# A change to a kernel

A Trainium2 kernel in Tile. Each change is traced through the code before it is run; then its result is given, and at the end why.

## The inputs

From the reference program:

~~~python
D_MODEL = 1024
BATCH = 1
SEQ = 128
DEPTH = 2
DEC_BATCH = 1
DEC_SEQ = 128
PAST_LEN = 128
GRID_W = 64
N_BRANCH = 4
BRANCH_W = D_MODEL // N_BRANCH
CHUNK = 64
Q_BLOCK = 128
D_FF = 2816
N_MOD = 9
RMS_EPS = 1e-6
A_N = 64
A_HEADS = BRANCH_W // A_N
A_W = A_HEADS * A_N
A_LORA_W = 64
A_LORA_A = 64
A_LORA_G = 160
A_GN_EPS = 64e-5
A_SIZES = (A_W, A_W, A_W, A_LORA_W, A_LORA_W, A_LORA_A, A_LORA_A, A_LORA_G)
A_COLS = 3 * A_W + 2 * A_LORA_W + 2 * A_LORA_A + A_LORA_G
B_HEADS = 4
B_DK = BRANCH_W // (2 * B_HEADS)
B_DV = BRANCH_W // B_HEADS
B_LORA = 16
GLA_TAU = 16.0
B_QK = B_HEADS * B_DK
B_V = B_HEADS * B_DV
B_SIZES = (B_QK, B_QK, B_V, B_LORA, B_LORA, B_V)
B_COLS = 2 * B_QK + 2 * B_V + 2 * B_LORA
C_HEADS = 4
C_DK = BRANCH_W // C_HEADS
C_DV = BRANCH_W // C_HEADS
CONV_W = 3
C_QKV = C_HEADS * (2 * C_DK + C_DV)
C_V = C_HEADS * C_DV
C_SIZES = (C_QKV, C_V, C_HEADS, C_HEADS, C_HEADS, C_HEADS)
C_COLS = C_QKV + C_V + 4 * C_HEADS
D_HD = 64
~~~

The reference program's inputs, by name, type and shape:

~~~text
x_prompt: float32 [1, 128, 1024]
x_sample: float32 [1, 128, 1024]
c: float32 [1, 1024]
cache_attn_k: float32 [1, 2, 128, 2, 64]
cache_attn_v: float32 [1, 2, 128, 2, 64]
state_rwkv: float32 [1, 2, 2, 4, 64, 64]
state_gla: float32 [1, 2, 2, 4, 32, 64]
state_delta: float32 [1, 2, 2, 4, 64, 64]
c_ctx: float32 [1024]
norm_g: float32 [2, 3, 1024]
w_mod: float32 [2, 1024, 9216]
b_mod: float32 [2, 9216]
ffn_w_in: float32 [2, 2, 1024, 5632]
ffn_w_out: float32 [2, 2, 2816, 1024]
w_in: float32 [2, 1024, 7632]
rwkv_mu: float32 [2, 1184]
rwkv_w0: float32 [2, 2, 256]
rwkv_w_up: float32 [2, 2, 64, 256]
rwkv_a0: float32 [2, 2, 256]
rwkv_a_up: float32 [2, 2, 64, 256]
rwkv_g_up: float32 [2, 160, 256]
rwkv_k_k: float32 [2, 256]
rwkv_k_a: float32 [2, 256]
rwkv_r_k: float32 [2, 4, 64]
rwkv_ln_g: float32 [2, 256]
rwkv_ln_b: float32 [2, 256]
gla_alpha_up: float32 [2, 2, 16, 128]
gla_alpha_b: float32 [2, 2, 128]
gla_norm_g: float32 [2, 64]
delta_conv: float32 [2, 3, 768]
delta_a_log: float32 [2, 2, 4]
delta_dt_bias: float32 [2, 2, 4]
delta_norm_g: float32 [2, 64]
attn_q_norm: float32 [2, 64]
attn_k_norm: float32 [2, 64]
w_branch: float32 [2, 4, 256, 1024]
w_out: float32 [2, 1024, 1024]
final_norm_g: float32 [1024]
~~~

## The kernel

This version passes the check below. Parts that the changes do not touch are left out, as marked.

~~~python
from contextlib import ExitStack
import math
import ml_dtypes
import numpy as np
import concourse.bass as bass
from concourse import mybir
F32 = mybir.dt.float32
F32R = mybir.dt.float32r
BF16 = mybir.dt.bfloat16
AF = mybir.ActivationFunctionType
ALU = mybir.AluOpType
AX = mybir.AxisListType
PSUM = bass.MemoryType.PSUM
DRAM = bass.MemoryType.DRAM
DEPTH = 2
# ... lines 16 to 19 left out
RAW_BUFS, HI_BUFS = 3, 4
# ... lines 21 to 23 left out
def constants():
# ... lines 25 to 34 left out
    wg = []
    for d in range(2):
        cols = []
        for l in LVLS:
            blk = (t // (2 * l)) * (2 * l)
            up = (t % (2 * l)) >= l
# ... lines 41 to 47 left out
        wg.append(np.concatenate([suf] + cols + [inc], 1))
    si = np.arange(128)[:, None] % 32
    ti = np.arange(32)[None, :]
    ms = [2.0 * f(si == ti)]
    t16 = np.arange(16)[None, :]
    for d in range(2):
        for l in (16, 8, 4, 2, 1):
            tt = (t16 // l) * 2 * l + t16 % l + (l if d == 0 else 0)
            su = (si % (2 * l)) >= l
            ms.append(f((si // (2 * l) == tt // (2 * l)) & (su if d else ~su)))
    parts["gmask"] = np.concatenate(ms, 1)
    parts["hsel"] = f(s // 32 == np.arange(4)[None, :])
    ch = np.arange(128) % 64
    ax, half, fr = ch // 32, (ch // 16) % 2, ch % 16
    tok = np.arange(128)
    pos = np.where(ax[:, None] == 0, tok[None, :] // 64, tok[None, :] % 64).astype(np.float32)
    inv = (1.0 / (np.float32(10000.0) ** (np.arange(0, 32, 2, dtype=np.float32) / np.float32(32)))).astype(np.float32)
    ang = (pos * inv[fr][:, None]).astype(np.float32)
    parts["cos"] = f(np.cos(ang))
    parts["sin"] = f(np.sin(ang)) * np.where(half == 0, -1.0, 1.0).astype(np.float32)[:, None]
    parts["perm"] = f((s ^ 16) == t)
    off, o = {}, 0
    for k, v in parts.items():
        off[k] = (o, v.shape[1])
        o += v.shape[1]
    return (np.ascontiguousarray(np.concatenate(list(parts.values()), 1)), off,
            np.concatenate(wg, 1).astype(ml_dtypes.bfloat16))
CONSTS, COFF, CONSTB = constants()
class Net:
    def __init__(self, ctx, tc, ia, oa, dbg=None):
        self.tc, self.nc, self.ia, self.oa, self.dbg = tc, tc.nc, ia, oa, dbg or {}
        nc = self.nc
        E = ctx.enter_context
        self.cp = E(tc.tile_pool(name="cp", bufs=1))
        self.raw = E(tc.tile_pool(name="raw", bufs=RAW_BUFS))
        self.hl = E(tc.tile_pool(name="hl", bufs=HI_BUFS))
        self.hp = E(tc.tile_pool(name="hp", bufs=1))
        self.sm = E(tc.tile_pool(name="sm", bufs=2))
        self.ps = E(tc.tile_pool(name="ps", bufs=2, space=PSUM))
        self.pw = E(tc.tile_pool(name="pw", bufs=3, space=PSUM))
# ... lines 88 to 97 stand in the diff
        self.zb = self.cp.tile([1, 512], BF16, name="zb")
        nc.gpsimd.memset(self.zb, 0.0)
        self.cols = {}
    def col(self, v):
        if v not in self.cols:
            t = self.cp.tile([128, 1], F32, name=f"col{len(self.cols)}")
# ... lines 104 to 108 left out
    def wkt(self, name="wk"):
        return self.pw.tile([128, 512], F32, tag="wk", name=name)
    def act(self, out, in_, func, bias=0.0, scale=1.0, accum=None):
        kw = {} if accum is None else {"accum_out": accum}
        if isinstance(bias, float) and bias != 0.0:
            p0 = out.base_partition() if hasattr(out, "base_partition") else 0
            bias = self.col(bias)[p0:p0 + out.shape[0]]
        self.nc.scalar.activation(out, in_, func, bias=bias, scale=scale, **kw)
# ... lines 117 to 127 left out
    def tr(self, out, in_):
        p0 = in_.base_partition()
        n = in_.shape[0]
        self.nc.tensor.transpose(out, in_, self.ident[p0:p0 + n, p0:p0 + n])
    def split(self, hi, lo, src):
        self.act(hi, src, AF.Copy)
# ... lines 134 to 137 left out
    def wload(self, srcs, nk, nc_):
        raw = self.raw.tile([128, 1088], F32, tag="raw", name="raw")
        rv = raw[:, :nk * nc_].rearrange("p (k c) -> p k c", k=nk)
        for o, v in srcs:
            self.nc.sync.dma_start(out=rv[:, :, o:o + v.shape[2]], in_=v)
        def part(k0, n):
# ... lines 144 to 146 left out
            self.split(hi[:, :w], lo[:, :w], raw[:, k0 * nc_:k0 * nc_ + w])
            return [p[:, :w].rearrange("p (k c) -> p k c", k=n) for p in (hi, lo)]
        return part
    def gemm(self, out2, wview, nkc, xhi, xlo, step=4, ncol=256, segs=None):
        k0 = 0
        nm = (ncol + 127) // 128
        while k0 < nkc:
# ... lines 154 to 159 left out
            for kk in range(0, nk, 2):
                n2 = min(2, nk - kk)
                wh, wl = part(kk, n2)
                for m in range(nm):
                    o = out2[:, m * 256:(m + 1) * 256]
                    sl = slice(m * 128, (m + 1) * 128)
                    for k in range(n2):
                        kc = k0 + kk + k
                        self.mm(o, wh[:, k, sl], xhi[:, kc, :], start=(kc == 0 and m == 0), stop=False)
                        self.mm(o, wh[:, k, sl], xlo[:, kc, :], start=False, stop=False)
# ... lines 170 to 211 stand in the diff
            self.ts(d[:, 20:24], P[:, 10:14], 0.5, None, ALU.mult)
            self.ts(d[:, 24:26], P[:, 16:18], 0.5, None, ALU.mult)
# ... lines 214 to 230 stand in the diff
        nc.gpsimd.memset(self.cT, 0.0)
        self.act(self.cT[:, :, 0:2], self.G[:, 0:16].rearrange("p (s k) -> p k s", s=2), AF.Silu)
        self.mod = [self.cp.tile([128, 72, 2], F32, name=f"mod{l}") for l in range(DEPTH)]
    def mod_part(self, pool, l, q):
        nc = self.nc
        w = self.ia["w_mod"][l].rearrange("(k p) c -> p k c", p=128)
        na = 2 if q < 4 else 1
        acc = self.py.tile([128, 512], F32, tag="y", name="acc")
        for k in range(8):
            for a in range(na):
                raw = pool.tile([128, 1024], F32, tag="mraw", name="mraw", bufs=6)
                c0 = q * 2048 + a * 1024
                nc.sync.dma_start(out=raw[:, :1024], in_=w[:, k, c0:c0 + 1024])
                for j in range(4):
                    self.mm(acc[32 * j:32 * j + 32, 256 * a:256 * a + 256], self.cT[:, k, :],
                            raw[:, 256 * j:256 * j + 256], k == 0 and a == 0, k == 7 and a == na - 1)
                yield
        row = pool.tile([128, 512], F32, tag="mrow", name="modrow", bufs=2)
        nc.vector.tensor_copy(row[:, :256 * na], acc[:, :256 * na])
        p = self.py.tile([128, 512], F32, tag="y", name="acct")
        for c in range(2 * na):
            self.tr(p[:, c * 128:(c + 1) * 128], row[:, c * 128:(c + 1) * 128])
        for a in range(na):
            v = p[:, 256 * a:256 * a + 256].rearrange("p (c j e) -> p j c e", c=2, j=4)[:, :, :, 0:2]
            k0 = 16 * q + 8 * a
            b = self.bm[l][:, k0:k0 + 8].rearrange("p (j c) -> p j c", j=4).unsqueeze(3)
# ... lines 257 to 259 left out
    def fill(self, n):
        tc = self.tc
        tc.cur_priority += PRIO
        for _ in range(n):
# ... lines 264 to 266 left out
    def modcols(self, l, i):
        P, _ = self.P[l]
# ... lines 269 to 292 left out
    def adaln(self, l, i):
# ... lines 294 to 296 left out
        with self.tc.tile_pool(name="ad", bufs=1) as ap:
# ... lines 298 to 305 left out
    def ffn(self, l, w, i, parts):
# ... lines 307 to 312 left out
        with self.tc.tile_pool(name="zp", bufs=1) as zp:
# ... lines 314 to 339 left out
    def brow(self, pool, ap1, n, name, off=0, tile=None):
        if tile is None:
            tile = pool.tile([128, n], F32, name=name)
            off = 0
        self.nc.sync.dma_start(out=tile[:, off:off + n], in_=ap1.partition_broadcast(128))
        return tile
# ... lines 346 to 354 left out
    def t(self, tag, shape, dtype=F32, name=None, bufs=None):
        return self.mx.tile(shape, dtype, tag=tag, name=name or tag, bufs=bufs)
    def mixing(self, l):
# ... lines 358 to 360 left out
        with self.tc.tile_pool(name="mx", bufs=1) as mx:
# ... lines 362 to 381 left out
    def brow(self, tile, off, n, ap1):
        self.nc.sync.dma_start(out=tile[:, off:off + n], in_=ap1.partition_broadcast(128))
# ... lines 384 to 399 left out
    def proj_a(self, l):
        P, d = self.P[l]
# ... lines 402 to 416 left out
    def proj_c(self, l):
        P, _ = self.P[l]
# ... lines 419 to 443 left out
    def proj_t(self, l):
# ... lines 445 to 447 left out
        self.VD = self.t("VD", [128, 2, 128])
        self.SC = self.t("SC", [128, 2, 16])
        pt = [self.mmt("pT"), self.mmt("pT")]
        for k0 in range(0, 8, 2):
            part = self.wload([(0, w[:, k0:k0 + 2, B0 + 256:B0 + 512]), (256, w[:, k0:k0 + 2, D0 + 384:D0 + 512]),
                               (384, w[:, k0:k0 + 2, C0 + 1024:C0 + 1040])], 2, 400)
            for k in range(2):
                kc = k0 + k
                wh, wl = part(k, 1)
                for s in range(2):
                    o = pt[s][:, :400]
                    xh, xl = hhi[:, kc, s * 128:(s + 1) * 128], hlo[:, kc, s * 128:(s + 1) * 128]
                    self.mm(o, xh, wh[:, 0], start=(kc == 0), stop=False)
                    self.mm(o, xl, wh[:, 0], start=False, stop=False)
                    self.mm(o, xh, wl[:, 0], start=False, stop=(kc == 7))
        for s in range(2):
            self.act(self.VB[:, s], pt[s][:, 0:256], AF.Copy)
            nc.vector.tensor_copy(self.VD[:, s], pt[s][:, 256:384])
            nc.vector.tensor_copy(self.SC[:, s], pt[s][:, 384:400])
    def proj_b(self, l):
# ... lines 468 to 472 left out
        self.act(self.QB[:, 0], pv[:, 0], AF.Copy, scale=32 ** -0.5)
        self.act(self.QB[:, 1], pv[:, 1], AF.Copy)
        self.SRB = self.proj_gate(B0 + 544, "SRB")
    def proj_d(self, l):
        w, (hhi, hlo) = self.win, self.h
        self.QD = self.t("QD", [128, 2, 3, 128])
# ... lines 479 to 481 left out
        for s in range(2):
            self.act(self.QD[:, s, 0:2], pv[:, s], AF.Copy)
        p = self.mmt("pD")
        self.gemm(p, w[:, :, D0 + 256:D0 + 384], 8, hhi, hlo, ncol=128)
        self.act(self.QD[:, :, 2], p[:, :256].rearrange("p (s t) -> p s t", s=2), AF.Copy)
    def rwkv_front(self, l):
        nc, ia, C = self.nc, self.ia, self.C
        P, dv = self.P[l]
        PA = self.PA
        r, k, v = PA[:, 0:2], PA[:, 2:4], PA[:, 4:6]
# ... lines 492 to 513 stand in the diff
        for d in range(2):
            p = self.wkt()
            for s in range(2):
                self.mm(p[:, 256 * s:256 * s + 256], th[64 * d:64 * d + 64, s], wup[64 * d:64 * d + 64], True, True)
            self.tt(sg[:, :, 256 * d:256 * d + 256], p.rearrange("p (s c) -> p s c", s=2),
                    w0[:, 256 * d:256 * d + 256].unsqueeze(1).to_broadcast([128, 2, 256]), ALU.add)
# ... lines 520 to 522 left out
        for d in range(2):
            p = self.wkt()
            for c in range(2):
                self.mm(p[:, 256 * c:256 * c + 256], aup[64 * d:64 * d + 64, 128 * c:128 * c + 128],
# ... lines 527 to 533 left out
        for c in range(2):
            self.ts(krv[:, c], k[:, c], P[:, 14 + c:15 + c], None, ALU.mult)
# ... lines 536 to 542 left out
        self.VA = VA = self.t("VA", [128, 2, 256])
        p = self.wkt()
        for s in range(2):
            for c in range(2):
# ... lines 547 to 557 stand in the diff
        self.ts(sgd[0:32, 1], sgd[0:32, 1], 0.5, 0.5, ALU.mult, ALU.add)
        p = self.wkt()
        for c in range(2):
            o = p[:, 256 * c:256 * c + 256]
            self.mm(o, gup[:, 0, 128 * c:128 * c + 128], sgd[:, 0], True, False)
            self.mm(o, gup[0:32, 1, 128 * c:128 * c + 128], sgd[0:32, 1], False, True)
        self.gA = self.t("gA", [128, 512])
        self.act(self.gA, p, AF.Copy)
        self.SA = SA = self.t("S", [128, 4, 2, 4, 128], name="SA")
# ... lines 567 to 572 left out
        for d in range(2):
            wr = C["wr_f"] if d == 0 else C["wr_b"]
            masks = C["lt_le"] if d == 0 else C["gt_ge"]
            strict = masks[:, 0:128].unsqueeze(1).to_broadcast([128, 2, 128])
            incl = masks[:, 128:256].unsqueeze(1).to_broadcast([128, 2, 128])
# ... lines 578 to 580 left out
            em = self.t("em", [128, 2, 1], bufs=2)
            el = self.t("el", [128, 2, 1], bufs=2)
# ... lines 583 to 605 left out
            S0s = self.t("S0s", [128, 2, 128])
            self.tt(S0s, S0T[:, 2 * d:2 * d + 2], em.to_broadcast([128, 2, 128]), ALU.mult)
            for s in range(2):
                sd = 2 * s + d
                def prod(j, e):
                    p = self.wkt()
                    rows = slice(64 * e, 64 * e + 64)
# ... lines 613 to 658 left out
    def gather(self, S, sd, d):
# ... lines 660 to 662 left out
        for b in range(4):
            rows = slice(32 * b, 32 * b + 32)
# ... lines 665 to 670 left out
    def inverse(self, S):
        nc = self.nc
        d2 = self.dr.tile([4, 16, 32, 32], F32, tag="d2", name="d2")
        L = self.t("a4", [64, 32, 32], name="Lb")
        nc.sync.dma_start(out=L, in_=self.d1.rearrange("b y s t -> (b y) s t"))
        T = self.t("b4", [64, 32, 32], name="Tb")
        nc.gpsimd.memset(T, 0.0)
        nc.gpsimd.memset(T.rearrange("p a b -> p (a b)")[:, 0:1024:33], 1.0)
        for j in range(31):
# ... lines 680 to 682 left out
            a = L[:, j, j + 1:32].unsqueeze(1).to_broadcast([64, n, m])
            b = T[:, 0:n, j:j + 1].to_broadcast([64, n, m])
            self.tt(tv, a, b, ALU.mult)
            self.tt(T[:, 0:n, j + 1:32], T[:, 0:n, j + 1:32], tv, ALU.subtract)
        nc.sync.dma_start(out=d2.rearrange("b y s t -> (b y) s t"), in_=T)
        TA = self.t("TA", [128, 16, 32])
        for b in range(4):
            nc.sync.dma_start(out=TA[32 * b:32 * b + 32], in_=d2[b].rearrange("y s t -> s y t"))
        TB = self.t("GB", [128, 2, 4, 32], name="TB")
# ... lines 692 to 694 left out
    def solve(self, S, U, sd, d):
        flat = lambda r: U[r, sd].rearrange("p h v -> p (h v)")
        for n in range(4):
            i = n if d == 0 else 3 - n
            rows = slice(32 * i, 32 * i + 32)
            if d == 0 and n:
                p = self.wkt("sv")
                for h in range(4):
                    self.mm(p[rows, 64 * h:64 * h + 64], S[0:32 * i, sd, 0, h, 32 * i:32 * i + 32], U[0:32 * i, sd, h],
                            True, True)
                self.tt(flat(rows), flat(rows), p[rows, 0:256], ALU.subtract)
            p = self.wkt("sv")
            for h in range(4):
                T = self.TA[rows, 4 * sd + h] if d == 0 else self.TB[rows, sd // 2, h]
                self.mm(p[rows, 64 * h:64 * h + 64], T, U[rows, sd, h], True, True)
            self.act(flat(rows), p[rows, 0:256], AF.Copy)
            if d == 1 and i:
                left = slice(0, 32 * i)
                p = self.wkt("sv")
                for h in range(4):
# ... lines 715 to 725 stand in the diff
        UA, SA = self.UA, self.SA
        for s in range(2):
            for d in range(2):
                sd = 2 * s + d
# ... lines 730 to 732 left out
                if s == 0:
                    p = self.wkt()
                    for c in range(2):
                        o = p[:, 128 * c:128 * c + 128]
# ... lines 737 to 743 stand in the diff
        p = self.wkt()
        self.mm(p, C["bo"], y, True, True)
        self.stt(y, p, -1.0 / 64, y, ALU.mult, ALU.add)
        rs = self.t("rsn", [128, 512])
# ... lines 748 to 751 left out
        for c in range(2):
            self.ts(o[:, c], yv[:, c], P[:, 38 + c:39 + c], P[:, 40 + c:41 + c], ALU.mult, ALU.add)
# ... lines 754 to 756 left out
    def ymix(self, m, y):
        self.dump("y" + "ABCD"[m], y)
        hi = self.t("yhi", [128, 2, 256], F32R, bufs=2)
        lo = self.t("ylo", [128, 2, 256], F32R, bufs=2)
        self.split(hi, lo, y.rearrange("p c s t -> p c (s t)"))
        self.Y = getattr(self, "Y", {})
        self.Y[m] = (hi, lo)
    def delta_front(self, l):
        nc, ia, C = self.nc, self.ia, self.C
# ... lines 766 to 781 stand in the diff
        VC = big[:, 2048:2560].rearrange("p (s c) -> p s c", s=2)
        rs = self.t("c4", [128, 1024], name="rsC")
        self.headnorm(QC[:, 0:2].rearrange("p c s t -> p (c s t)"), rs[:, 0:512], 512, 1.0, 1e-6, post=math.log(0.125))
        self.headnorm(QC[:, 2:4].rearrange("p c s t -> p (c s t)"), rs[:, 512:1024], 512, 1.0, 1e-6)
# ... lines 786 to 790 left out
        for s in range(2):
            for c in range(2):
                o = s * 256 + c * 128
                self.tr(p[:, o:o + 128], QC[:, 4 + c, s])
        nc.vector.tensor_copy(VC, p.rearrange("p (s c) -> p s c", s=2))
        self.KT = self.t("S0s", [128, 256], name="KT")
        p = self.wkt()
        for c in range(2):
            self.tr(p[:, 128 * c:128 * c + 128], KQ[:, 0, c, 0])
# ... lines 800 to 804 left out
        self.act(ea, ab[:, 0:8], AF.Exp)
        gx = self.t("gx", [128, 2, 8])
        gl = self.t("gl", [128, 2, 8])
        self.tt(gx, self.SC[:, :, 8:16], ab[:, 8:16].unsqueeze(1).to_broadcast([128, 2, 8]), ALU.add)
# ... lines 809 to 812 left out
        self.stt(gl, gl, -1.0, ea.unsqueeze(1).to_broadcast([128, 2, 8]), ALU.mult, ALU.mult)
        self.wfin = w = self.t("wfin", [128, 8])
        p = self.wkt()
        self.mm(p[:, 0:4], C["gt_ge"][:, 0:128], gl[:, 0, 0:4], True, True)
        self.mm(p[:, 4:8], C["lt_le"][:, 0:128], gl[:, 0, 4:8], True, True)
# ... lines 818 to 838 left out
        for s in range(2):
            DM = []
            for d in range(2):
# ... lines 842 to 848 left out
                bm = self.t("w2", [128, 4, 128], name="bm")
                self.tt(bm, inc, be[:, s, 4 * d:4 * d + 4].unsqueeze(2).to_broadcast([128, 4, 128]), ALU.mult)
                self.tt(dm, dm, bm, ALU.mult)
                DM.append(dm)
            eh = lambda ap, e: ap.rearrange("p (c e) t -> p c e t", e=2)[:, :, e]
            for e in range(2):
                rows = slice(64 * e, 64 * e + 64)
                pg = self.wkt("pg")
                for c in range(2):
                    self.mm(pg[:, 256 * c:256 * c + 256], KQ[rows, s, c, 0], KQ[rows, s, c].rearrange("p j t -> p (j t)"),
# ... lines 859 to 865 left out
            for d in range(2):
# ... lines 867 to 869 left out
                else:
                    p = self.wkt()
                    for c in range(2):
                        self.mm(p[:, 128 * c:128 * c + 128], EK[:, d, c, 0], S0[:, d, c], True, True)
                        self.mm(self.yC[:, 256 + 128 * c:384 + 128 * c], S0[:, d, c], EK[:, d, c, 1], False, False)
                    self.tt(U, VC[:, s], p[:, 0:256], ALU.subtract)
    def delta_back(self, l):
        P, dv = self.P[l]
        UD, SD = self.UD, self.SD
        for s in range(2):
            for d in range(2):
# ... lines 881 to 884 left out
                if s == 0:
                    wu = self.t("kd", [128, 4, 64], name="wu")
                    self.tt(wu, UD[:, sd], self.wfin[:, 4 * d:4 * d + 4].unsqueeze(2).to_broadcast([128, 4, 64]), ALU.mult)
                    p = self.wkt()
# ... lines 889 to 895 stand in the diff
        rs = self.t("rsn", [128, 512])
        self.headnorm(yp, rs, 512, 1.0 / 64, 1e-6)
        y = self.t("yo", [128, 2, 2, 128])
        yv = yp.rearrange("p (s c t) -> p c s t", s=2, c=2)
        rv = rs.rearrange("p (s c t) -> p c s t", s=2, c=2)
        for c in range(2):
            self.stt(y[:, c], yv[:, c], gcol, rv[:, c], ALU.mult, ALU.mult)
        self.tt(y, y, sr.rearrange("p (c s t) -> p c s t", c=2, s=2), ALU.mult)
        self.ymix(m, y)
    def gla(self, l):
# ... lines 906 to 924 stand in the diff
        for s in range(2):
            self.mm(p[:, 256 * s:256 * s + 256], self.PA[32:64, 9, s], up[32:64], True, True)
        self.tt(la.rearrange("p (s c) -> p s c", s=2), p.rearrange("p (s c) -> p s c", s=2),
                ab.unsqueeze(1).to_broadcast([128, 2, 256]), ALU.add)
# ... lines 929 to 933 left out
        for i, tag in enumerate(("w1a", "w1b", "w1c")):
            b = self.t(tag, [128, 512], BF16, name=f"la{i}")
            self.act(b, la, AF.Copy)
            if i < 2:
                self.tt(la, la, b, ALU.subtract)
            lp.append(b)
        yB = self.py.tile([128, 512], F32, tag="y", name="yB")
        self.mm(yB, self.zb[:, 0:128], self.zb, True, False)
        gmask = C["gmask"]
        for s in range(2):
            qx = self.t("kd", [128, 4, 128], name="qx")
            for h in range(4):
                self.act(qx[:, h], q[:, s], AF.Identity, scale=C["hsel"][:, h:h + 1])
            AT = self.t("kka", [128, 4, 128], name="AT")
            Dg = self.t("Dg", [128, 4, 32])
            zqq = self.t("S0T", [128, 2, 4, 64], name="zqq")
# ... lines 950 to 953 left out
            self.tt(Dg, p[:, 0:128].rearrange("p (h t) -> p h t", h=4),
                    gmask[:, 0:32].unsqueeze(1).to_broadcast([128, 4, 32]), ALU.mult)
            Zs = []
            o = 1 if s == 0 else 0
            for d in range(2):
                c0 = 1152 * d + (0 if s == 0 else 128)
                Z = self.t("cd"[d] + "4", [128, 8, 128], name="Z")
# ... lines 961 to 972 left out
                for i, lv in enumerate(LVLS):
# ... lines 974 to 976 left out
                    kv = half(Z[:, o + i])[:, su]
# ... lines 978 to 982 left out
                    if lv == 64:
# ... lines 984 to 986 left out
                        self.act(AT[s0:s0 + 64, :, t0:t0 + 64], p[s0:s0 + 64, 0:256].rearrange("p (h t) -> p h t", h=4),
                                 AF.Copy)
# ... lines 989 to 995 left out
                    else:
# ... lines 997 to 1002 left out
                        self.tt(X, pc[:, 64 * g:64 * g + 64].rearrange("p (h t) -> p h t", h=4),
                                gmask[:, m0:m0 + 16].unsqueeze(1).to_broadcast([128, 4, 16]), ALU.mult)
# ... lines 1005 to 1007 left out
            for b in range(4):
                r = slice(32 * b, 32 * b + 32)
                self.act(AT[r, :, 32 * b:32 * b + 32], Dg[r], AF.Copy)
            for h in range(4):
                self.mm(self.yhead(yB, s, h), self.VB[:, s, 64 * h:64 * h + 64], AT[:, h], False, False)
            for d in range(2):
                if s == 1:
                    for c in range(2):
                        self.mm(yB[:, 256 + 128 * c:384 + 128 * c], S0[:, d, c], Zs[d][:, 7], False, False)
                else:
                    p = self.wkt()
                    self.tr(p[:, 0:128], Zs[d][:, 0])
                    kt = self.t("ktB", [128, 128])
                    nc.vector.tensor_copy(kt, p[:, 0:128])
                    p = self.wkt()
# ... lines 1023 to 1031 stand in the diff
        nc, ia, C = self.nc, self.ia, self.C
        P, dv = self.P[l]
        QD = self.QD
        rs = self.t("c4", [128, 768], name="rsD")
        qf = QD.rearrange("p s c t -> p (s c t)")
        self.headnorm(qf, rs, 768, 1.0 / 64, 1e-6)
# ... lines 1038 to 1057 stand in the diff
        bc = lambda nm: C[nm].unsqueeze(1).to_broadcast([128, 3, 128])
        self.tt(rot, p[:, 0:384].rearrange("p (c t) -> p c t", c=3), bc("sin"), ALU.mult)
        self.tt(QD[:, 1], QD[:, 1], bc("cos"), ALU.mult)
        self.tt(QD[:, 1, 0:2], QD[:, 1, 0:2], rot[:, 0:2], ALU.add)
        self.tt(KK[:, 128:256], QD[:, 1, 2], rot[:, 2], ALU.add)
        yD = self.t("S0T", [128, 2, 2, 128], name="yoD")
        for s in range(2):
            nk = 1 + s
            Pm = self.t("e4", [128, 4, 256], name="Pm")
            st = self.t("pst", [128, 3, 4], bufs=2)
            for n in range(2):
                p = self.wkt()
                rows = slice(64 * n, 64 * n + 64)
                kt = QD[rows, 0, 2] if s == 0 else KK[rows]
                for g in range(2):
                    self.mm(p[:, 256 * g:256 * g + 128 * nk], QD[rows, s, g], kt, True, True)
                pv = p.rearrange("p (g t) -> p g t", g=2)[:, :, :128 * nk]
                nc.vector.tensor_reduce(st[:, 0, 2 * n:2 * n + 2], pv, AX.X, ALU.max)
                self.ts(st[:, 1, 2 * n:2 * n + 2], st[:, 0, 2 * n:2 * n + 2], -0.125, None, ALU.mult)
                for g in range(2):
                    h = 2 * n + g
                    self.act(Pm[:, h, :128 * nk], pv[:, g], AF.Exp, scale=0.125, bias=st[:, 1, h:h + 1],
                             accum=st[:, 2, h:h + 1])
            nc.vector.reciprocal(st[:, 0], st[:, 2])
            self.tt(Pm[:, :, :128 * nk], Pm[:, :, :128 * nk], st[:, 0].unsqueeze(2).to_broadcast([128, 4, 128 * nk]),
                    ALU.mult)
            PT = []
            for kb in range(nk):
                p = self.wkt()
                for h in range(4):
                    self.tr(p[:, 128 * h:128 * h + 128], Pm[:, h, 128 * kb:128 * kb + 128])
                pt = self.t("m1", [128, 4, 128], name="PT", bufs=2)
                self.act(pt, p.rearrange("p (h t) -> p h t", h=4), AF.Copy)
                PT.append(pt)
            vs = [self.VD[:, 0]] if s == 0 else [cv, self.VD[:, 1]]
# ... lines 1093 to 1102 left out
    def branch(self, l, m, first=False):
        w, (hhi, hlo) = self.win, self.h
        yhi, ylo = self.Y[m]
        wb = self.ia["w_branch"][l, m].rearrange("(k p) c -> p k c", p=128)
        for j in range(4):
            th = self.t("th", [128, 2, 256], bufs=2)
# ... lines 1109 to 1121 left out
    def merge_out(self, l):
        ghi = self.t("big10", [128, 8, 256], F32R, name="ghi")
        glo = self.t("S", [128, 8, 256], F32R, name="glo")
# ... lines 1125 to 1127 left out
        wo = self.ia["w_out"][l].rearrange("(k p) c -> p k c", p=128)
# ... lines 1129 to 1131 left out
            self.residual(p, j, ga)
    def finish(self):
        nc = self.nc
        ctx = ExitStack()
# ... lines 1136 to 1185 stand in the diff
~~~

## The check

Each version is built for the chip and then run in the instruction-level simulator with its race detector on. The run must end, and the outputs must be finite and agree with the reference within bounds. A version can fail by a data race, a semaphore race, a deadlock, NaN or inf, wrong values, a read of memory that it has not written, or a refusal by the build. The simulator fills memory that was never written with NaN and refuses most reads of bytes that still belong to an earlier tile. Tile gives a tile its slot at its first write; tiles of one tag take their slots in the order in which the code first writes them, while other ready work may be reordered; a deadlock over slots is found when the kernel is built.

## Change 1, to the kernel above

~~~diff
--- before.py
+++ after.py
@@ -88,10 +88,9 @@
         self.py = E(tc.tile_pool(name="py", bufs=3, space=PSUM))
         self.dr = E(tc.tile_pool(name="dr", bufs=2, space=DRAM))
         cst = self.cp.tile([128, CONSTS.shape[1]], F32, name="cst")
-        nc.sync.dma_start(out=cst, in_=ia["consts"])
+        self.cst = cst
         self.C = {k: cst[:, o:o + n] for k, (o, n) in COFF.items()}
         self.wg = self.cp.tile([128, CONSTB.shape[1]], BF16, name="wg")
-        nc.sync.dma_start(out=self.wg, in_=ia["constb"])
         self.ident = self.C["ident"]
         self.ones = self.cp.tile([128, 128], F32, name="ones")
         nc.gpsimd.memset(self.ones, 1.0)
@@ -170,42 +169,18 @@
                         self.mm(o, wl[:, k, sl], xhi[:, kc, :], start=False,
                                 stop=(kc == nkc - 1 and m == nm - 1))
             k0 += nk
-    def load_rows(self, items, name):
-        nc = self.nc
-        r = self.raw.tile([128, 1088], F32, tag="raw", name="rows")[:, 0:128]
-        nc.gpsimd.memset(r, 0.0)
-        for row, c, v in items:
-            nc.sync.dma_start(out=r[row:row + v.shape[0], c:c + v.shape[1]], in_=v)
-        p = self.wkt()
-        self.tr(p[:, :128], r)
-        o = self.cp.tile([128, 128], F32, name=name)
-        nc.vector.tensor_copy(o, p[:, :128])
-        return o
     def params_g(self):
-        ia = self.ia
-        r2 = lambda ap: ap.rearrange("(n w) -> n w", w=128)
-        self.P, self.bm = [], []
-        self.G = self.load_rows([(0, 0, r2(ia["c_ctx"])), (8, 0, ia["c"].rearrange("o (n w) -> (o n) w", w=128)),
-                                 (16, 0, r2(ia["final_norm_g"]))], "prm_g")
-        self.bm = [self.load_rows([(0, 0, r2(ia["b_mod"][l]))], f"bm{l}") for l in range(DEPTH)]
+        self.G = self.cp.tile([128, 24 + 72 * DEPTH], F32, name="prm_g")
+        self.nc.sync.dma_start(out=self.G, in_=self.ia["pk_g"])
+        self.bm = [self.G[:, 24 + 72 * l:96 + 72 * l] for l in range(DEPTH)]
+    def consts(self):
+        self.nc.sync.dma_start(out=self.cst, in_=self.ia["consts"])
+        self.nc.sync.dma_start(out=self.wg, in_=self.ia["constb"])
     def params(self):
-        ia = self.ia
-        r2 = lambda ap: ap.rearrange("(n w) -> n w", w=128)
-        one = lambda ap: ap.unsqueeze(0)
         self.P = []
         for l in range(DEPTH):
-            it = [(0, 0, ia["rwkv_mu"][l, 0:1152].rearrange("(n w) -> n w", w=128)),
-                  (9, 0, one(ia["rwkv_mu"][l, 1152:1184])),
-                  (10, 0, ia["rwkv_a0"][l].rearrange("d (n w) -> (d n) w", w=128)),
-                  (14, 0, r2(ia["rwkv_k_k"][l])), (16, 0, r2(ia["rwkv_k_a"][l])),
-                  (18, 0, ia["rwkv_r_k"][l].rearrange("(n a) w -> n (a w)", a=2)),
-                  (20, 0, ia["delta_conv"][l].rearrange("d (n w) -> (d n) w", w=128)),
-                  (38, 0, r2(ia["rwkv_ln_g"][l])), (40, 0, r2(ia["rwkv_ln_b"][l])),
-                  (46, 0, ia["norm_g"][l].rearrange("d (n w) -> (d n) w", w=128))]
-            for i, nm in enumerate(("gla_norm_g", "delta_norm_g", "attn_q_norm", "attn_k_norm")):
-                for j in range(2):
-                    it.append((42 + i, 64 * j, one(ia[nm][l])))
-            P = self.load_rows(it, f"prm{l}")
+            P = self.cp.tile([128, PRM], F32, name=f"prm{l}")
+            self.nc.sync.dma_start(out=P, in_=self.ia["pk_p"][l])
             d = self.cp.tile([128, 32], F32, name=f"drv{l}")
             self.ts(d[:, 0:10], P[:, 0:10], -1.0, 1.0, ALU.mult, ALU.add)
             self.ts(d[:, 10:20], P[:, 0:10], 0.5, None, ALU.mult)
@@ -214,17 +189,9 @@
             self.ts(d[:, 26:28], P[:, 42:44], 0.5, None, ALU.mult)
             self.P.append((P, d))
     def load_x(self):
-        nc = self.nc
         self.xT = self.cp.tile([128, 8, 256], F32, name="xT")
-        for s, nm in enumerate(("x_prompt", "x_sample")):
-            for h in range(2):
-                xt = self.raw.tile([128, 1088], F32, tag="raw", name="raw")
-                nc.scalar.dma_start(out=xt[:, :512], in_=self.ia[nm][0, :, h * 512:(h + 1) * 512])
-                p = self.wkt()
-                for k in range(4):
-                    self.tr(p[:, k * 128:(k + 1) * 128], xt[:, k * 128:(k + 1) * 128])
-                nc.vector.tensor_copy(self.xT[:, 4 * h:4 * h + 4, s * 128:(s + 1) * 128],
-                                      p.rearrange("p (k t) -> p k t", k=4))
+        for h in range(2):
+            self.nc.scalar.dma_start(out=self.xT[:, 4 * h:4 * h + 4], in_=self.ia["pk_x"][:, 4 * h:4 * h + 4])
     def cond(self):
         nc = self.nc
         self.cT = self.cp.tile([128, 8, 32], F32, name="cT")
@@ -492,22 +459,16 @@
         flat = lambda ap: ap.rearrange("p s t -> p (s t)")
         wup = self.t("w1a", [128, 256], name="wup")
         aup = self.t("w1b", [128, 256], name="aup")
-        nc.sync.dma_start(out=wup, in_=ia["rwkv_w_up"][l].rearrange("d j c -> (d j) c"))
-        nc.sync.dma_start(out=aup, in_=ia["rwkv_a_up"][l].rearrange("d j c -> (d j) c"))
         gs = self.t("e4", [128, 4, 256], name="gs")
         gup, sgd = gs[:, 0:2], gs[:, 2:4]
-        nc.sync.dma_start(out=gup[:, 0], in_=ia["rwkv_g_up"][l, 0:128])
-        nc.sync.dma_start(out=gup[0:32, 1], in_=ia["rwkv_g_up"][l, 128:160])
         w0 = self.t("w2", [128, 512], name="w0")
-        for d in range(2):
-            self.brow(w0, 256 * d, 256, ia["rwkv_w0"][l, d])
-        S0 = self.t("S0", [128, 4, 128], name="S0A")
-        nc.gpsimd.memset(S0, 0.0)
-        for d in range(2):
-            for h in range(4):
-                e = h % 2
-                nc.sync.dma_start(out=S0[64 * e:64 * e + 64, 2 * d + h // 2, 64 * e:64 * e + 64],
-                                  in_=ia["state_rwkv"][0, l, d, h])
+        S0T = self.t("S0T", [128, 4, 128])
+        pk = ia["pk_a"][l]
+        nc.sync.dma_start(out=wup, in_=pk[:, 0:256])
+        nc.sync.dma_start(out=aup, in_=pk[:, 256:512])
+        nc.sync.dma_start(out=w0, in_=pk[:, 512:1024])
+        nc.sync.dma_start(out=gup, in_=pk[:, 1024:1536].rearrange("p (a c) -> p a c", a=2))
+        nc.sync.dma_start(out=S0T, in_=pk[:, 1536:2048].rearrange("p (j t) -> p j t", j=4))
         th = self.t("w1c", [128, 2, 128], name="thw")
         self.act(th, PA[:, 6], AF.Tanh)
         sg = self.t("a4", [128, 2, 512], name="sg")
@@ -547,11 +508,6 @@
                 o = s * 256 + c * 128
                 self.tr(p[:, o:o + 128], v[:, c, s])
         nc.vector.tensor_copy(VA, p.rearrange("p (s c) -> p s c", s=2))
-        p = self.wkt()
-        for j in range(4):
-            self.tr(p[:, 128 * j:128 * j + 128], S0[:, j])
-        S0T = self.t("S0T", [128, 4, 128])
-        nc.vector.tensor_copy(S0T, p.rearrange("p (j t) -> p j t", j=4))
         self.act(sgd[:, 0], flat(PA[:, 8]), AF.Tanh, scale=0.5)
         self.act(sgd[0:32, 1], flat(PA[0:32, 9]), AF.Tanh, scale=0.5)
         self.ts(sgd[:, 0], sgd[:, 0], 0.5, 0.5, ALU.mult, ALU.add)
@@ -715,11 +671,9 @@
                     self.mm(p[left, 64 * h:64 * h + 64], S[rows, sd, 0, h, left], U[rows, sd, h], True, True)
                 self.tt(flat(left), flat(left), p[left, 0:256], ALU.subtract)
     def state_out(self, p, dst):
-        sf = self.t("sfin", [128, 2, 128], bufs=1)
-        self.nc.vector.tensor_copy(sf, p[:, 0:256].rearrange("p (c k) -> p c k", c=2))
-        for h in range(4):
-            e = h % 2
-            self.nc.sync.dma_start(out=dst[h], in_=sf[64 * e:64 * e + 64, h // 2, 64 * e:64 * e + 64])
+        sf = self.t("sfin", [128, 256], bufs=1)
+        self.act(sf, p[:, 0:256], AF.Copy)
+        self.nc.sync.dma_start(out=dst, in_=sf)
     def rwkv_back(self, l):
         C = self.C
         P, dv = self.P[l]
@@ -737,7 +691,7 @@
                         self.mm(o, UA[:, sd, 2 * c:2 * c + 2].rearrange("p h v -> p (h v)"), self.fin[d][:, c, 0],
                                 True, False)
                         self.mm(o, self.VA[:, 0, 128 * c:128 * c + 128], self.fin[d][:, c, 1], False, True)
-                    self.state_out(p, self.oa["new_state_rwkv"][0, l, d])
+                    self.state_out(p, self.oa["o_rwkv"][l, d])
         self.mm(self.yA, self.zb[:, 0:128], self.zb, False, True)
         y = self.t("m1", [128, 512], name="ysA", bufs=2)
         self.act(y, self.yA, AF.Copy)
@@ -766,16 +720,8 @@
         P, dv = self.P[l]
         QC = self.QC
         S0 = self.t("S0", [128, 2, 2, 128], name="S0C")
-        nc.gpsimd.memset(S0, 0.0)
-        for d in range(2):
-            for h in range(4):
-                e = h % 2
-                nc.sync.dma_start(out=S0[64 * e:64 * e + 64, d, h // 2, 64 * e:64 * e + 64],
-                                  in_=ia["state_delta"][0, l, d, h])
-        ab = self.t("ab", [128, 16])
-        for d in range(2):
-            self.brow(ab, 4 * d, 4, ia["delta_a_log"][l, d])
-            self.brow(ab, 8 + 4 * d, 4, ia["delta_dt_bias"][l, d])
+        nc.sync.dma_start(out=S0, in_=ia["pk_c"][l].rearrange("p (d c v) -> p d c v", d=2, c=2))
+        ab = P[:, 70:86]
         big = self.t("big10", [128, 2560], name="delta")
         KQ = big[:, 0:1024].rearrange("p (s c j t) -> p s c j t", s=2, c=2, j=2)
         EK = big[:, 1024:2048].rearrange("p (d c j t) -> p d c j t", d=2, c=2, j=2)
@@ -889,7 +835,7 @@
                     for c in range(2):
                         self.mm(p[:, 128 * c:128 * c + 128], self.KT[:, 128 * c:128 * c + 128],
                                 wu[:, 2 * c:2 * c + 2].rearrange("p h v -> p (h v)"), True, True)
-                    self.state_out(p, self.oa["new_state_delta"][0, l, d])
+                    self.state_out(p, self.oa["o_delta"][l, d])
         self.mm(self.yC, self.zb[:, 0:128], self.zb, False, True)
         self.headout(self.yC, 2, dv[:, 27:28], self.SRC)
     def headout(self, yp, m, gcol, sr):
@@ -906,19 +852,13 @@
         nc, ia, C = self.nc, self.ia, self.C
         P, dv = self.P[l]
         q, k = self.QB[:, 0], self.QB[:, 1]
-        up = self.t("S0s", [64, 256], name="upB")
-        nc.gpsimd.memset(up[32:64], 0.0)
-        nc.sync.dma_start(out=up[32:48, 0:128], in_=ia["gla_alpha_up"][l, 0])
-        nc.sync.dma_start(out=up[48:64, 128:256], in_=ia["gla_alpha_up"][l, 1])
+        up = self.t("S0s", [128, 256], name="upB")
         ab = self.t("kd", [128, 256], name="abB")
-        for d in range(2):
-            self.brow(ab, 128 * d, 128, ia["gla_alpha_b"][l, d])
         S0 = self.t("S0", [128, 2, 2, 128], name="S0B")
-        nc.gpsimd.memset(S0, 0.0)
-        for d in range(2):
-            for h in range(4):
-                nc.sync.dma_start(out=S0[32 * h:32 * h + 32, d, h // 2, 64 * (h % 2):64 * (h % 2) + 64],
-                                  in_=ia["state_gla"][0, l, d, h])
+        pk = ia["pk_b"][l]
+        nc.sync.dma_start(out=up, in_=pk[:, 0:256])
+        nc.sync.dma_start(out=ab, in_=pk[:, 256:512])
+        nc.sync.dma_start(out=S0, in_=pk[:, 512:1024].rearrange("p (d c v) -> p d c v", d=2, c=2))
         la = self.t("w2", [128, 512], name="laB")
         lb = self.t("En", [128, 512], name="lbB")
         p = self.wkt()
@@ -1023,9 +963,7 @@
                     self.mm(p[:, 0:256], kt, self.VB[:, 0], True, True)
                     sf = self.t("sfin", [128, 256], name="sfB")
                     nc.vector.tensor_copy(sf, p[:, 0:256])
-                    for h in range(4):
-                        nc.sync.dma_start(out=self.oa["new_state_gla"][0, l, d, h],
-                                          in_=sf[32 * h:32 * h + 32, 64 * h:64 * h + 64])
+                    nc.sync.dma_start(out=self.oa["o_gla"][l, d], in_=sf)
         self.mm(yB, self.zb[:, 0:128], self.zb, False, True)
         self.headout(yB, 1, dv[:, 26:27], self.SRB)
     def attention(self, l):
@@ -1038,20 +976,12 @@
         rv = rs.rearrange("p (s c t) -> p s c t", s=2, c=3)
         self.stt(QD[:, :, 0:2], QD[:, :, 0:2], P[:, 44:45], rv[:, :, 0:2], ALU.mult, ALU.mult)
         self.stt(QD[:, :, 2], QD[:, :, 2], P[:, 45:46], rv[:, :, 2], ALU.mult, ALU.mult)
-        p = self.wkt()
-        self.tr(p[:, 0:128], QD[:, 0, 2])
-        kc = self.t("ktB", [128, 128], name="kcO")
-        nc.vector.tensor_copy(kc, p[:, 0:128])
-        nc.sync.dma_start(out=self.oa["new_cache_attn_k"][0, l].rearrange("t h d -> t (h d)"), in_=kc)
-        nc.sync.dma_start(out=self.oa["new_cache_attn_v"][0, l].rearrange("t h d -> t (h d)"), in_=self.VD[:, 0])
-        ck = self.t("S0s", [128, 128], name="ckD")
+        nc.sync.dma_start(out=self.oa["o_k"][l], in_=QD[:, 0, 2])
+        nc.sync.dma_start(out=self.oa["o_v"][l], in_=self.VD[:, 0])
         cv = self.t("cvD", [128, 128])
-        nc.sync.dma_start(out=ck, in_=ia["cache_attn_k"][0, l].rearrange("t h d -> t (h d)"))
-        nc.sync.dma_start(out=cv, in_=ia["cache_attn_v"][0, l].rearrange("t h d -> t (h d)"))
         KK = self.t("w1a", [128, 256], name="KK")
-        p = self.wkt()
-        self.tr(p[:, 0:128], ck)
-        nc.vector.tensor_copy(KK[:, 0:128], p[:, 0:128])
+        nc.sync.dma_start(out=KK[:, 0:128], in_=ia["pk_d"][l, :, 0:128])
+        nc.sync.dma_start(out=cv, in_=ia["pk_d"][l, :, 128:256])
         p = self.wkt()
         self.mm(p[:, 0:384], C["perm"], QD[:, 1].rearrange("p c t -> p (c t)"), True, True)
         rot = self.t("En", [128, 3, 128], name="rotD")
@@ -1136,50 +1066,99 @@
         r = self.rstd(ctx.enter_context(self.tc.tile_pool(name="fin", bufs=1)))
         for k in range(8):
             self.stt(self.xT[:, k], self.xT[:, k], self.G[:, 16 + k:17 + k], r, ALU.mult, ALU.mult)
-        for s, nm in enumerate(("y_prompt", "y_sample")):
-            for h in range(2):
-                p = self.wkt()
-                for k in range(4):
-                    self.tr(p[:, 128 * k:128 * k + 128], self.xT[:, 4 * h + k, 128 * s:128 * s + 128])
-                o = self.raw.tile([128, 1088], F32, tag="raw", name="raw")
-                self.act(o[:, :512], p, AF.Copy)
-                nc.sync.dma_start(out=self.oa[nm][0, :, 512 * h:512 * h + 512], in_=o[:, :512])
+            self.nc.sync.dma_start(out=self.oa["o_y"][:, k], in_=self.xT[:, k])
         ctx.close()
 def build(tc, ia, oa):
     with ExitStack() as ctx:
         net = Net(ctx, tc, ia, oa)
         net.params_g()
+        net.load_x()
         net.cond()
         with tc.tile_pool(name="m0", bufs=1) as pool:
             for _ in net.mod_part(pool, 0, 0):
                 pass
-        net.load_x()
+        net.consts()
         net.params()
         for l in range(DEPTH):
             net.ffn(l, 0, 0, [(l, 1), (l, 2), (l, 3)])
             net.mixing(l)
             net.ffn(l, 1, 2, [(l, 4)] + ([(l + 1, 0)] if l + 1 < DEPTH else []))
         net.finish()
-INS = ["x_prompt", "x_sample", "c", "cache_attn_k", "cache_attn_v", "state_rwkv", "state_gla", "state_delta", "c_ctx",
-       "norm_g", "w_mod", "b_mod", "ffn_w_in", "ffn_w_out", "w_in", "rwkv_mu", "rwkv_w0", "rwkv_w_up", "rwkv_a0",
-       "rwkv_a_up", "rwkv_g_up", "rwkv_k_k", "rwkv_k_a", "rwkv_r_k", "rwkv_ln_g", "rwkv_ln_b", "gla_alpha_up",
-       "gla_alpha_b", "gla_norm_g", "delta_conv", "delta_a_log", "delta_dt_bias", "delta_norm_g", "attn_q_norm",
-       "attn_k_norm", "w_branch", "w_out", "final_norm_g"]
-OUTS = [("y_prompt", (1, 128, 1024)), ("y_sample", (1, 128, 1024)),
-        ("new_cache_attn_k", (1, DEPTH, 128, 2, 64)), ("new_cache_attn_v", (1, DEPTH, 128, 2, 64)),
-        ("new_state_rwkv", (1, DEPTH, 2, 4, 64, 64)), ("new_state_gla", (1, DEPTH, 2, 4, 32, 64)),
-        ("new_state_delta", (1, DEPTH, 2, 4, 64, 64))]
+PRM = 86
+WEIGHTS = ["w_mod", "ffn_w_in", "ffn_w_out", "w_in", "w_branch", "w_out"]
+OUTS = [("o_y", (128, 8, 256)), ("o_k", (DEPTH, 128, 128)), ("o_v", (DEPTH, 128, 128)),
+        ("o_rwkv", (DEPTH, 2, 128, 256)), ("o_gla", (DEPTH, 2, 128, 256)), ("o_delta", (DEPTH, 2, 128, 256))]
+def pack(i):
+    f = lambda a: np.asarray(a)
+    rows = lambda a: f(a).reshape(-1, 128)
+    L = range(DEPTH)
+    o = {n: f(i[n]) for n in WEIGHTS}
+    o["consts"], o["constb"] = CONSTS, CONSTB
+    x = np.stack([f(i["x_prompt"])[0], f(i["x_sample"])[0]])
+    o["pk_x"] = x.reshape(2, 128, 8, 128).transpose(3, 2, 0, 1).reshape(128, 8, 256)
+    o["pk_g"] = np.concatenate([rows(i["c_ctx"]), rows(i["c"]), rows(i["final_norm_g"]), rows(i["b_mod"])]).T
+    P, A, B, C, D_ = [], [], [], [], []
+    spread = lambda v: np.broadcast_to(f(v).reshape(1, -1), (128, f(v).size))
+    for l in L:
+        g = lambda n: f(i[n])[l]
+        mu = np.zeros((10, 128), np.float32)
+        mu.reshape(-1)[:1184] = g("rwkv_mu")
+        two = lambda n: np.concatenate([g(n), g(n)]).reshape(1, 128)
+        r = [mu, rows(g("rwkv_a0")), rows(g("rwkv_k_k")), rows(g("rwkv_k_a")), rows(g("rwkv_r_k")),
+             rows(g("delta_conv")), rows(g("rwkv_ln_g")), rows(g("rwkv_ln_b")), two("gla_norm_g"), two("delta_norm_g"),
+             two("attn_q_norm"), two("attn_k_norm"), rows(g("norm_g"))]
+        P.append(np.concatenate([np.concatenate(r).T, spread(g("delta_a_log")), spread(g("delta_dt_bias"))], 1))
+        gup = np.zeros((128, 2, 256), np.float32)
+        gup[:, 0], gup[:32, 1] = g("rwkv_g_up")[:128], g("rwkv_g_up")[128:]
+        st = f(i["state_rwkv"])[0, l]
+        S = np.zeros((128, 2, 2, 128), np.float32)
+        for d in range(2):
+            for h in range(4):
+                e = 64 * (h % 2)
+                S[e:e + 64, d, h // 2, e:e + 64] = st[d, h].T
+        A.append(np.concatenate([g("rwkv_w_up").reshape(128, 256), g("rwkv_a_up").reshape(128, 256), spread(g("rwkv_w0")),
+                                 gup.reshape(128, 512), S.reshape(128, 512)], 1))
+        up = np.zeros((128, 256), np.float32)
+        up[32:48, :128], up[48:64, 128:] = g("gla_alpha_up")
+        st = f(i["state_gla"])[0, l]
+        S = np.zeros((128, 2, 2, 128), np.float32)
+        for d in range(2):
+            for h in range(4):
+                e = 64 * (h % 2)
+                S[32 * h:32 * h + 32, d, h // 2, e:e + 64] = st[d, h]
+        B.append(np.concatenate([up, spread(g("gla_alpha_b")), S.reshape(128, 512)], 1))
+        st = f(i["state_delta"])[0, l]
+        S = np.zeros((128, 2, 2, 128), np.float32)
+        for d in range(2):
+            for h in range(4):
+                e = 64 * (h % 2)
+                S[e:e + 64, d, h // 2, e:e + 64] = st[d, h]
+        C.append(S.reshape(128, 512))
+        D_.append(np.concatenate([f(i["cache_attn_k"])[0, l].reshape(128, 128).T,
+                                  f(i["cache_attn_v"])[0, l].reshape(128, 128)], 1))
+    for n, v in zip("pabcd", (P, A, B, C, D_)):
+        o["pk_" + n] = np.stack(v)
+    return {"in_" + k: np.ascontiguousarray(v) for k, v in o.items()}
+def unpack(o):
+    y = o["o_y"].reshape(128, 8, 2, 128).transpose(2, 3, 1, 0).reshape(2, 1, 128, 1024)
+    heads = lambda a, n: np.stack([a.reshape(DEPTH, 2, 4, n, 4, 64)[:, :, h, :, h] for h in range(4)], 2)[None]
+    def pairs(a):
+        a = a.reshape(DEPTH, 2, 2, 64, 2, 2, 64)
+        return np.stack([a[:, :, h % 2, :, h // 2, h % 2] for h in range(4)], 2)[None]
+    kv = lambda a: a.reshape(1, DEPTH, 128, 2, 64)
+    r = (y[0], y[1], kv(o["o_k"].transpose(0, 2, 1)), kv(o["o_v"]), pairs(o["o_rwkv"]), heads(o["o_gla"], 32),
+         pairs(o["o_delta"]))
+    return tuple(np.ascontiguousarray(v) for v in r)
 def kernel(**inputs):
     import concourse.bacc as _bacc
     import concourse.tile as _tile
     from concourse.bass_utils import run_bass_kernel_spmd as _run
     nc = _bacc.Bacc("TRN2", target_bir_lowering=False, num_devices=1)
-    arrays = {f"in_{n}": np.ascontiguousarray(inputs[n]) for n in INS}
-    arrays["in_consts"], arrays["in_constb"] = CONSTS, CONSTB
+    arrays = pack(inputs)
     ia = {k[3:]: nc.dram_tensor(k, a.shape, mybir.dt.from_np(a.dtype), kind="ExternalInput").ap()
           for k, a in arrays.items()}
     oa = {n: nc.dram_tensor("out_" + n, s, F32, kind="ExternalOutput").ap() for n, s in OUTS}
-    with _tile.TileContext(nc) as tc:
+    with _tile.TileContext(nc, pool_alloc_mode="queue") as tc:
         build(tc, ia, oa)
     r = _run(nc, [arrays], core_ids=[0])
-    return tuple(r.results[0]["out_" + n] for n, _ in OUTS)
+    return unpack({n: r.results[0]["out_" + n] for n, _ in OUTS})
~~~

### Trace

1. Hunks in the diff's order.
 - `__init__`: the two DMAs into `cst` and `self.wg` go; `self.cst = cst` is added as a handle.
 - `load_rows` is removed. `params_g` loads `G` [128, 24 + 72*DEPTH] with one DMA, and `bm` becomes slices of it. A new method `consts()` holds the two removed DMAs. `params` loads `P` [128, 86] per layer.
 - `load_x`: four staged transposes become two DMAs on the scalar queue into `xT`.
 - `rwkv_front`: one packed array `pk_a` feeds `wup`, `aup`, `w0`, `gup` and `S0T`; the `S0` tile, its memset and four transposes go.
 - `state_out`: `sf` is [128, 256], written by ACT, and one DMA stores it.
 - `rwkv_back`, `delta_back`: new destinations `o_rwkv`, `o_delta`.
 - `delta_front`: `S0` comes from `pk_c`, `ab` is `P[:, 70:86]`.
 - `gla`: `up`, `ab`, `S0` come from `pk_b`, and `o_gla` is stored whole.
 - `attention`: K is stored untransposed, the cache arrives from `pk_d`, and tags `ktB` and `S0s` lose one user each.
 - `finish`, `build`, host side: `o_y`, a new call order, `pack`, `unpack`, `pool_alloc_mode="queue"`.

2. `__init__`. `self.C` holds slices of `cst`, and `self.ident = self.C["ident"]` is one of them. With the DMA gone, the bytes of `cst` have one writer in the printed code: `self.nc.sync.dma_start(out=self.cst, in_=self.ia["consts"])` in `consts()`. The question is which reads of `cst` come before that call. The `build` order decides: `params_g()`, `load_x()`, `cond()`, the loop over `mod_part(pool, 0, 0)`, then `consts()`, then `params()`.

3. `params_g` before `consts()`. It no longer transposes; it issues one DMA into `G`. Columns: 8 + 8 + 8 + 72*2 = 168 on the host, and 24 + 144 = 168 on the chip. `bm[0]` is 24:96 and `bm[1]` is 96:168, 72 columns each. The host order `c_ctx`, `c`, `final_norm_g`, `b_mod` gives 0:8, 8:16, 16:24, 24:168, which matches `self.G[:, 0:16]` and `self.G[:, 16 + k:17 + k]`. No constant is read here.

4. `load_x` before `consts()`. For h = 0 and 1 the DMA writes `xT[:, 0:4]` and `xT[:, 4:8]`, all 256 columns of each. The host transposes (s, t, k, p) to (p, k, s, t), so column 128*s + t is right. No identity is used.

5. `cond` before `consts()`. `cT` is cleared by GpSimd, then ACT writes columns 0:2 from `G`. The bias is 0.0, so `act` does not call `col`. No slice of `cst` appears.

6. `mod_part(pool, 0, 0)` before `consts()`. With q = 0, na = 2. First trip, k = 0, a = 0: DMA into `raw`, then four matmuls of `self.cT[:, 0, :]` against `raw`, with start true. A middle trip, k = 4, a = 1, has start and stop false. Last trip, k = 7, a = 1, has stop true. Sixteen yields are consumed by `for _ in net.mod_part(pool, 0, 0): pass`, and the loop resumes the generator after the sixteenth, so the tail runs as well. No matmul up to here reads `cst`.

7. The tail of the same generator: `row` is written by `tensor_copy`, and then `for c in range(2 * na): self.tr(p[:, c * 128:(c + 1) * 128], row[:, c * 128:(c + 1) * 128])` runs for c = 0, 1, 2, 3. `tr` is printed in full: `self.nc.tensor.transpose(out, in_, self.ident[p0:p0 + n, p0:p0 + n])`. Here p0 = 0 and n = 128, so all of `ident` [128, 128] inside `cst` is an operand. The Trainium skill's page on TensorE describes the transpose as a matmul with the identity as an operand, so these bytes really are read.

8. Could something have written `cst` by then? The `__init__` hunk prints the whole stretch from `self.py` to `self.ones`; no write to `cst` is in it. The lines before `consts()` in `build` are printed in full. Could the later DMA be moved ahead of the transposes? Tile traces dependencies in program order. The four reads come first, so the DMA is a write after those reads and has to wait for them; reordering of ready work cannot supply the identity. The read therefore finds `cst` without a first write on every schedule, and since Tile gives a slot at the first write, the tile has not even been given its bytes by a writer. In the old order `__init__` loaded `cst` first, which is what made this transpose sound.

9. Does the result matter? `p` feeds `self.mod[0]` through the view `v`, so the fault sits on the main path. The read itself already breaks the check.

10. `params` and `P`. Rows of the host pack: 10 mu, 4 a0 (14), 2 (16), 2 (18), 2 (20), 18 conv (38), 2 (40), 2 (42), four norms (46), 24 `norm_g` (70), then 8 + 8 to 86. That equals `PRM`, and `P[:, 70:86]` gives a_log then dt_bias, as `ab[:, 0:8]` and `ab[:, 8:16]` expect.

11. `rwkv_front`. Widths 256 + 256 + 512 + 512 + 512 = 2048 match the slices 0:256, 256:512, 512:1024, 1024:1536, 1536:2048. `S0T` was the transpose of a matrix with diagonal 64-blocks; the host writes `st[d, h].T` into the same block with zeros elsewhere, at index 2*d + h // 2. The first write of tag `S0T` moves earlier, and no printed line of this method uses that tag in between. `sgd` is still written by ACT.

12. `state_out` and the stores. `sf` is 128 x 256, as is `o_rwkv[l, d]`. ACT reads PSUM columns 0:256, all written by the two c trips. On the host `pairs` picks row half h % 2, chunk h // 2, column half h % 2, as the old per-head DMAs did. `heads` picks rows 32*h and columns 64*h for gla, again equal to the old slices.

13. `gla` and `attention`. `up` rows 32:64 carry both halves with zeros off the blocks, and `up[32:64]` is the only part in the printed matmul. `KK[:, 0:128]` is the transposed cache key from the host, and `KK[:, 128:256]` is still written by the add. `o_k` receives channels by tokens and `unpack` transposes it. DMA touches only SBUF and DRAM here, so the Trainium skill's ban on DMA to PSUM is respected. `finish` stores each `xT[:, k]` after its `stt`.

14. What `pool_alloc_mode="queue"` does cannot be read from the printed lines, so it carries no weight. The packing is consistent wherever checked. The ranked fault is the call order: `net.consts()` stands after the `mod_part` loop whose four transposes read `self.ident`. It is certain on every schedule and is met before anything else. The forecast is a read of memory never written; a refusal by the builder for a tile without a first write is the lesser alternative.

Verdict before the run: it reads memory that it has not written, or goes out of bounds (chance of passing: 4 in 100).

### Result

The version read memory that it had not written, or went out of bounds.

~~~text
RuntimeError: Attempt to read data for sbuf tensor cst_81 (id: 6) accessed memory that's uninitialized
~~~

## Trying a fix

Steps 7 and 8 found this fault. `cst_81` in the message is `cst`, whose slice `ident` feeds the four transposes in the tail of `mod_part(pool, 0, 0)`. `net.consts()` has to precede that loop; placed there, both packed DMAs stay separate from `__init__`.

~~~diff
--- before.py
+++ after.py
@@ -1075,8 +1075,8 @@
         net.load_x()
         net.cond()
+        net.consts()
         with tc.tile_pool(name="m0", bufs=1) as pool:
             for _ in net.mod_part(pool, 0, 0):
                 pass
-        net.consts()
         net.params()
         for l in range(DEPTH):
~~~

The DMA into `cst` now comes before the first `self.tr` in program order, so each transpose waits for it; `params_g`, `load_x` and `cond` read no constant. No tile is added and `cst` keeps its size. The remaining risk is a fault that the early stop hid: a packed layout meeting a left-out reader, or the effect of `pool_alloc_mode="queue"`. The packing counts held in the trace, so a pass is likely. Chance of passing: 87 in 100.

The patched version passed the check.

The run confirms that loading `cst` before the generator's tail cures the fault; a chip did not run it. "`net.consts()` has to precede that loop" is too strong: as far as the printed lines show, only the identity columns are needed, and they need only be loaded ahead of the four transposes in the generator's tail. The patch gives up placing the constant loads behind the first modulation. A separate earlier load into `self.ident` alone could keep most of that. No run tested the packing hunks alone.

## Why change 1 failed

Before the change, the load in `__init__` came ahead of every call in `build`, so it protected every transpose.

A chip would be harmed too (not run): the Trainium skill's TensorE page makes the identity an operand, `out = in.T @ identity`, so whatever SBUF held would enter `p`, and through it probably `self.mod[0]`, whose write is in lines left out.

The trace in hindsight. The forecast was right. Step 7 decided it by finding `ident` in the tail's transposes, and step 8 by showing that no write precedes them and that the later DMA must follow the reads. One count in step 1 is wrong: "four staged transposes" in `load_x`. The old loops run 2 for s, 2 for h and 4 for k, so 16 transposes through four staging tiles. Nothing rested on it. The result settles the alternative in step 14: the run reported the read itself, and the build did not refuse `cst`, whose first write, in `consts()`, stands later in the code than the reads. That `pool_alloc_mode="queue"` stayed open did no damage: the patched version keeps it and passes.

To carry over. When a load of shared constants is moved later in the call order, follow every helper called before its new place, including a generator's tail after its last yield, for reads through slices of that tile such as `self.ident`.
